# Residual add followed by RMS normalisation with a gamma scale

A Trainium2 kernel in Tile, and a series of changes to it. Each change is traced through the code, then its result is given.

The kernel splits 65536 rows into 74 tiles of 3, 5 and then 7 rows per partition and runs hand-written sync, vector and scalar programs inside one critical section. The sync engine loads `x` into one of two `z` buffers and the residual into overlapping parts of `r_area`, and stores finished tiles. The vector engine adds the residual in two parts, takes reciprocals and scales by `gamma_tile`, while the scalar engine squares and accumulates rows and takes the square root. Tiles 3 to 72 run in `Fori` loops of two tiles per iteration on the vector and scalar engines, and the last tile is handled in four pieces. Counting semaphores per tile parity (`x_in`, `r_in`, `add_a`, `rms_a`, `done`, `s_out` and others) order the engines, and GPSIMD clears them at the end.

## The reference

~~~python
import numpy as np
def setup_inputs():
    batch, seq, dim = 32, 2048, 2048
    return {
        "x": np.random.randn(batch, seq, dim).astype(np.float32),
        "residual": np.random.randn(batch, seq, dim).astype(np.float32),
        "gamma": np.ones(dim, dtype=np.float32),
        "eps": np.float32(1e-6),
    }
def reference(x: np.ndarray, residual: np.ndarray, gamma: np.ndarray,
              eps: float) -> np.ndarray:
    z = x + residual
    rms = np.sqrt(np.mean(z ** 2, axis=-1, keepdims=True) + eps)
    return (z / rms * gamma).astype(np.float32)
import numpy as _np_drawn
_drawn = setup_inputs
def setup_inputs():
    _np_drawn.random.seed(128762925)
    return _drawn()
~~~

## The kernel

This version passes the check below.

~~~python
from contextlib import ExitStack
import concourse.bass as bass
import concourse.tile as tile
from concourse import bass_utils, mybir
from concourse._compat import with_exitstack
@with_exitstack
def kernel_body(
    ctx: ExitStack,
    tc: tile.TileContext,
    x: bass.AP,
    residual: bass.AP,
    gamma: bass.AP,
    eps: float,
    out: bass.AP,
):
    nc = tc.nc
    P = nc.NUM_PARTITIONS
    fp32 = mybir.dt.float32
    Act = mybir.ActivationFunctionType
    mult = mybir.AluOpType.mult
    x_f = x.flatten_outer_dims()
    r_f = residual.flatten_outer_dims()
    o_f = out.flatten_outer_dims()
    n_rows, D = x_f.shape
    R = 7
    STEP = 4
    U = 16
    lead = [3, 5]
    n_full = (n_rows // P - sum(lead)) // R
    sizes = lead + [R] * n_full
    starts = [0]
    for k in sizes:
        starts.append(starts[-1] + P * k)
    assert starts[-1] == n_rows
    n_tiles = len(sizes)
    last = n_tiles - 1
    LO = 3
    n_iter = (last - LO) // 2
    HI = LO + 2 * n_iter
    assert n_iter >= 1
    def rows(t, i):
        k = sizes[i]
        return t[starts[i] : starts[i] + P * k, :].rearrange("(p r) m -> p r m", r=k)
    inv_d = 1.0 / float(D)
    def sb(name, shape):
        return ctx.enter_context(nc.sbuf_tensor(name, shape, fp32))
    def ps(name, shape):
        return ctx.enter_context(nc.psum_tensor(name, shape, fp32))
    sems = []
    def sem(name):
        sems.append(ctx.enter_context(nc.semaphore(name)))
        return sems[-1]
    ctx.enter_context(tc.tile_critical())
    z = [sb(f"z{p}", [P, R, D]) for p in range(2)]
    r_area = sb("r_area", [P, R + STEP, D])
    eps_tile = sb("eps_tile", [P, 1])
    ssq = [[sb(f"ssq{p}{h}", [P, 4]) for h in range(2)] for p in range(2)]
    rms = [[sb(f"rms{p}{h}", [P, 4]) for h in range(2)] for p in range(2)]
    rstd = [[sb(f"rstd{p}{h}", [P, 4]) for h in range(2)] for p in range(2)]
    tail_ssq = sb("tail_ssq", [P, R])
    tail_rms = sb("tail_rms", [P, R])
    tail_rstd = sb("tail_rstd", [P, R])
    sq_junk = ps("sq_junk", [P, D])
    gamma_tile = ps("gamma_tile", [P, D])
    names = ["x_in", "r_in", "s_out", "add_a", "add_b", "rms_a", "rms_b", "done"]
    ev = {k: [sem(f"{k}{p}") for p in range(2)] for k in names}
    x_tail = [sem(f"x_tail{k}") for k in range(4)]
    g_in = sem("g_in")
    dve = sem("dve_own")
    act = sem("act_own")
    s_tail = sem("s_tail")
    fin = sem("fin")
    tail_ev = {k: sem(f"tail_{k}") for k in ("add", "rms", "done")}
    tail = [(0, 2), (2, 4), (4, 6), (6, 7)]
    def entry(i):
        if i == 0:
            return R + STEP - sizes[0]
        return 0 if i % 2 else STEP
    def parts(i):
        if i == 0:
            return [(0, 2), (2, sizes[0])]
        k = sizes[i] if i < 2 else R
        return [(STEP, k), (0, STEP)] if i % 2 else [(0, R - STEP), (R - STEP, R)]
    class Turn:
        def __init__(self, i, it=None):
            self.i, self.it, self.p = i, it, i % 2
        def at(self, d):
            n = ((self.i + d) // 2 + 1) * U
            return n if self.it is None else self.it * (U // 2) + n
        def wait(self, eng, kind, d=0):
            eng.wait_ge(ev[kind][(self.i + d) % 2], self.at(d))
    def inc(ins, kind, i):
        return ins.then_inc(ev[kind][i % 2], U)
    def load_x(sp, t, d=0):
        i = t.i + d
        inc(sp.dma_start(out=z[i % 2][:, : sizes[i], :], in_=rows(x_f, i)), "x_in", i)
    def load_r(sp, t, d=0):
        i = t.i + d
        e = entry(i)
        inc(
            sp.dma_start(out=r_area[:, e : e + sizes[i], :], in_=rows(r_f, i)),
            "r_in",
            i,
        )
    def sp_turn(sp, t):
        i = t.i
        t.wait(sp, "done", -1)
        inc(
            sp.dma_start(out=rows(o_f, i - 1), in_=z[(i - 1) % 2][:, : sizes[i - 1], :]),
            "s_out",
            i - 1,
        )
        if i == last:
            return
        t.wait(sp, "add_a")
        load_r(sp, t, 1)
        t.wait(sp, "s_out", -1)
        if i + 1 == last:
            for k, (a, b) in enumerate(tail):
                sp.dma_start(
                    out=z[last % 2][:, a:b, :], in_=rows(x_f, last)[:, a:b, :]
                ).then_inc(x_tail[k], U)
        else:
            load_x(sp, t, 1)
    def add(v, i, a, b):
        e = entry(i)
        s = z[i % 2][:, a:b, :]
        return v.tensor_add(out=s, in0=s, in1=r_area[:, e + a : e + b, :])
    def scale(v, i, a, b, rs, c=0):
        for g in range(a, b):
            s = z[i % 2][:, g, :]
            ins = v.scalar_tensor_tensor(
                out=s,
                in0=s,
                scalar=rs[:, c + g - a : c + g - a + 1],
                in1=gamma_tile[:, :],
                op0=mult,
                op1=mult,
            )
        return ins
    def dve_turn(v, t, own):
        i, p = t.i, t.p
        t.wait(v, "x_in")
        t.wait(v, "r_in")
        (a0, b0), (a1, b1) = parts(i)
        inc(add(v, i, a0, b0), "add_a", i)
        inc(add(v, i, a1, b1), "add_b", i)
        for h, (a, b) in enumerate(parts(i)):
            n = b - a
            t.wait(v, "rms_a" if h == 0 else "rms_b")
            v.reciprocal(out=rstd[p][h][:, :n], in_=rms[p][h][:, :n]).then_inc(dve, U)
            v.wait_ge(dve, own(i, h))
            ins = scale(v, i, a, b, rstd[p][h])
        inc(ins, "done", i)
    class Chain:
        def __init__(self, eng, s):
            self.eng, self.s, self.n, self.base = eng, s, 0, None
        def wait(self):
            if self.n:
                self.eng.wait_ge(self.s, self.n if self.base is None else self.base + self.n)
        def next(self, ins):
            ins.then_inc(self.s, 1)
            self.n += 1
    def act_part(s, chain, src, a, b, sq, rm):
        for g in range(a, b):
            if g > a:
                chain.wait()
            chain.next(
                s.activation(
                    out=sq_junk[:, :],
                    in_=src[:, g, :],
                    func=Act.Square,
                    accum_out=sq[:, g - a : g - a + 1],
                )
            )
        chain.wait()
        return s.activation(
            out=rm, in_=sq[:, : b - a], func=Act.Sqrt, bias=eps_tile[:, :], scale=inv_d
        )
    def act_turn(s, t, chain):
        i, p = t.i, t.p
        for h, (a, b) in enumerate(parts(i)):
            chain.wait()
            t.wait(s, "add_a" if h == 0 else "add_b")
            inc(
                act_part(s, chain, z[p], a, b, ssq[p][h], rms[p][h][:, : b - a]),
                "rms_a" if h == 0 else "rms_b",
                i,
            )
    stage = r_area[:, 5:7, :].rearrange("p r m -> p (r m)")
    stage = stage.rearrange("p (a b) -> p a b", a=16)[:, :, : D // 16]
    def sync_program(sp):
        load_x(sp, Turn(0))
        load_r(sp, Turn(0))
        sp.wait_ge(tail_ev["add"], 1)
        for q in range(4):
            sp.dma_start(
                out=stage[32 * q : 32 * q + 1],
                in_=gamma.partition_broadcast(1).rearrange("p (a b) -> p a b", a=16),
            ).then_inc(g_in, U)
        load_r(sp, Turn(1))
        load_x(sp, Turn(1))
        for i in range(1, n_tiles):
            sp_turn(sp, Turn(i))
        for k, (a, b) in enumerate(tail):
            sp.wait_ge(tail_ev["done"], k + 1)
            sp.dma_start(
                out=rows(o_f, last)[:, a:b, :], in_=z[last % 2][:, a:b, :]
            ).then_inc(s_tail, U)
    def vector_program(v):
        v.memset(eps_tile[:, :], float(eps))
        v.memset(stage, 0.0).then_inc(tail_ev["add"], 1)
        v.wait_ge(g_in, 4 * U)
        v.stream_shuffle(gamma_tile[:, :].rearrange("p (a b) -> p a b", a=16), stage, [0] * 32)
        for i in range(LO):
            dve_turn(v, Turn(i), lambda i, h: (2 * i + h + 1) * U)
        with v.Fori(0, 2 * n_iter, 2) as it:
            for i in range(LO, LO + 2):
                dve_turn(v, Turn(i, it), lambda i, h: it * (2 * U) + (2 * i + h + 1) * U)
        for i in range(HI, last):
            dve_turn(v, Turn(i), lambda i, h: (2 * i + h + 1) * U)
        base = 2 * last * U
        t = Turn(last)
        t.wait(v, "r_in")
        def tail_scale(k):
            a, b = tail[k]
            v.wait_ge(tail_ev["rms"], k + 1)
            v.reciprocal(out=tail_rstd[:, a:b], in_=tail_rms[:, a:b]).then_inc(dve, U)
            v.wait_ge(dve, base + (k + 1) * U)
            scale(v, last, a, b, tail_rstd, a).then_inc(tail_ev["done"], 1)
        for k, (a, b) in enumerate(tail):
            v.wait_ge(x_tail[k], U)
            add(v, last, a, b).then_inc(tail_ev["add"], 1)
            if k:
                tail_scale(k - 1)
        tail_scale(len(tail) - 1)
    def scalar_program(s):
        chain = Chain(s, act)
        for i in range(LO):
            act_turn(s, Turn(i), chain)
        with s.Fori(0, 2 * n_iter, 2) as it:
            n = chain.n
            chain.base = it * R
            for i in range(LO, LO + 2):
                act_turn(s, Turn(i, it), chain)
            assert chain.n - n == 2 * R
        chain.base = None
        chain.n = n + 2 * R * n_iter
        for i in range(HI, last):
            act_turn(s, Turn(i), chain)
        for k, (a, b) in enumerate(tail):
            chain.wait()
            s.wait_ge(tail_ev["add"], k + 2)
            act_part(
                s, chain, z[last % 2], a, b, tail_ssq[:, a:b], tail_rms[:, a:b]
            ).then_inc(tail_ev["rms"], 1)
    sync_program(nc.sync)
    vector_program(nc.vector)
    scalar_program(nc.scalar)
    nc.gpsimd.wait_ge(ev["s_out"][(last - 1) % 2], ((last - 1) // 2 + 1) * U)
    nc.gpsimd.wait_ge(s_tail, U * len(tail))
    ids = [a.num for a in sems]
    assert ids == list(range(ids[0], ids[0] + len(ids)))
    nc.gpsimd.sem_clear(range(ids[0], ids[-1] + 1))
_INS = ['x', 'residual', 'gamma', 'eps']
_OUTS = [((32, 2048, 2048), 'float32')]
_NUMBERS = {'eps': 9.999999974752427e-07}
def kernel(**inputs):
    import numpy as _np
    import concourse.bacc as _bacc
    import concourse.tile as _tile
    from concourse import mybir as _mybir
    from concourse.bass_utils import run_bass_kernel_spmd as _run
    nc = _bacc.Bacc("TRN2", target_bir_lowering=False, num_devices=1)
    arrays, args = {}, []
    for name in _INS:
        if name in _NUMBERS:
            args.append(_NUMBERS[name])
            continue
        a = _np.ascontiguousarray(inputs[name])
        if a.dtype.kind in "iu":
            a = a.astype(_np.int64)
        arrays[f"in_{name}_dram"] = a
        args.append(nc.dram_tensor(f"in_{name}_dram", a.shape, _mybir.dt.from_np(a.dtype), kind="ExternalInput").ap())
    for i, (shape, dtype) in enumerate(_OUTS):
        dt = _mybir.dt.from_np(_np.dtype(dtype))
        args.append(nc.dram_tensor(f"out_{i}_dram", shape, dt, kind="ExternalOutput").ap())
    with _tile.TileContext(nc) as tc:
        kernel_body(tc, *args)
    r = _run(nc, [arrays], core_ids=[0])
    got = tuple(r.results[0][f"out_{i}_dram"] for i in range(len(_OUTS)))
    return got[0]
~~~

## The check

Each version is built for the chip and then run in the instruction-level simulator with its race detector on. The run must end, and the outputs must be finite and agree with the reference within bounds. A version can fail by a data race (a PSUM bank conflict among them), a semaphore race, a deadlock, NaN or inf, wrong values, a read of memory that it has not written, or a refusal by the build. The simulator fills memory that was never written with NaN and refuses most reads of bytes that still belong to an earlier tile. Tile gives a tile its slot at its first write; tiles of one tag take their slots in the order in which the code first writes them, while other ready work may be reordered; a deadlock over slots is found when the kernel is built.

## Change 1, to the kernel above

~~~diff
--- before.py
+++ after.py
@@ -41,6 +41,7 @@
     def rows(t, i):
         k = sizes[i]
         return t[starts[i] : starts[i] + P * k, :].rearrange("(p r) m -> p r m", r=k)
+    r_full = r_f[starts[2] :, :].rearrange("(n p r) m -> n p r m", p=P, r=R)
     inv_d = 1.0 / float(D)
     def sb(name, shape):
         return ctx.enter_context(nc.sbuf_tensor(name, shape, fp32))
@@ -69,7 +70,6 @@
     dve = sem("dve_own")
     act = sem("act_own")
     s_tail = sem("s_tail")
-    fin = sem("fin")
     tail_ev = {k: sem(f"tail_{k}") for k in ("add", "rms", "done")}
     tail = [(0, 2), (2, 4), (4, 6), (6, 7)]
     def entry(i):
@@ -98,7 +98,10 @@
         i = t.i + d
         e = entry(i)
         inc(
-            sp.dma_start(out=r_area[:, e : e + sizes[i], :], in_=rows(r_f, i)),
+            sp.dma_start(
+                out=r_area[:, e : e + sizes[i], :],
+                in_=rows(r_f, i) if t.it is None else r_full[t.it + (i - 2)],
+            ),
             "r_in",
             i,
         )
@@ -182,6 +185,8 @@
         for h, (a, b) in enumerate(parts(i)):
             chain.wait()
             t.wait(s, "add_a" if h == 0 else "add_b")
+            if h == 0 and i > 0:
+                load_r(s, t, 1)
             inc(
                 act_part(s, chain, z[p], a, b, ssq[p][h], rms[p][h][:, : b - a]),
                 "rms_a" if h == 0 else "rms_b",
@@ -238,15 +243,15 @@
         chain = Chain(s, act)
         for i in range(LO):
             act_turn(s, Turn(i), chain)
-        with s.Fori(0, 2 * n_iter, 2) as it:
+        with s.Fori(0, 2 * (n_iter - 1), 2) as it:
             n = chain.n
             chain.base = it * R
             for i in range(LO, LO + 2):
                 act_turn(s, Turn(i, it), chain)
             assert chain.n - n == 2 * R
         chain.base = None
-        chain.n = n + 2 * R * n_iter
-        for i in range(HI, last):
+        chain.n = n + 2 * R * (n_iter - 1)
+        for i in range(HI - 2, last):
             act_turn(s, Turn(i), chain)
         for k, (a, b) in enumerate(tail):
             chain.wait()
~~~

The change adds a `load_r` call to `act_turn`, gives `load_r` a loop-dependent source `r_full`, removes `fin`, and moves two scalar turns out of the loop. Two things are to be checked: whether each residual tile is written into `r_area` by one DMA that raises `r_in` once, and whether the scalar engine's loop and straight-line turns cover every tile with `chain.n` matching `act`.

`sp_turn` keeps `t.wait(sp, "add_a")` and `load_r(sp, t, 1)`, and `act_turn` now also calls `load_r(s, t, 1)` after its own `add_a` wait for every `i > 0`. At `i = 1` both engines wait for odd `add_a` at 16 and then issue a DMA of tile 2's residual into rows 4 to 10 of `r_area`, one on the SP queue and one on the ACT queue. Only the vector engine waits on `r_in`, so neither DMA waits for the other. Two writes of the same bytes are unordered, which is a data race at the first tile that both load.

The harm is more than identical bytes written twice. Even `r_in` stands at 16 after tile 0 and receives 32 more, reaching 48. Tile 4's threshold is 48, so its wait can pass before its own residual has landed.

The scalar turns hold: 34 iterations take tiles 3 to 70, `range(71, 73)` takes the other two, and `chain.n` is 15 + 14 * 34 = 491, the number of squares issued by then.

Verdict: it fails with a data race.

Result: the version failed with a data race.

~~~text
RaceCondition: Single-core race (core 0)
WRITE(r_area) without proper synchronization with prior op WRITE(r_area) that updates r_in0 to 32, but this WRITE only waited on r_in0 >= 16. Both are SDMA packets (numbered per (queue, engine) ring, over the whole run, in the order their producers registered them): prior is packets on HWDGE queue of SP (qSPDynamicHW) engines 0,1,2,3,4,5,6,7,8,9,10,11,12,13,14,15 (#9 on engine 0); current is packets on HWDGE queue of Activation (qActDynamicHW) engines 0,1,2,3,4,5,6,7,8,9,10,11,12,13,14,15 (#0 on engine 0): different DMA queues, and nothing but a waited semaphore orders packets across queues. R [cut]
[cut]
~~~

## Change 2, to the kernel above

~~~diff
--- before.py
+++ after.py
@@ -41,6 +41,7 @@
     def rows(t, i):
         k = sizes[i]
         return t[starts[i] : starts[i] + P * k, :].rearrange("(p r) m -> p r m", r=k)
+    r_full = r_f[starts[2] :, :].rearrange("(n p r) m -> n p r m", p=P, r=R)
     inv_d = 1.0 / float(D)
     def sb(name, shape):
         return ctx.enter_context(nc.sbuf_tensor(name, shape, fp32))
@@ -69,7 +70,6 @@
     dve = sem("dve_own")
     act = sem("act_own")
     s_tail = sem("s_tail")
-    fin = sem("fin")
     tail_ev = {k: sem(f"tail_{k}") for k in ("add", "rms", "done")}
     tail = [(0, 2), (2, 4), (4, 6), (6, 7)]
     def entry(i):
@@ -98,7 +98,10 @@
         i = t.i + d
         e = entry(i)
         inc(
-            sp.dma_start(out=r_area[:, e : e + sizes[i], :], in_=rows(r_f, i)),
+            sp.dma_start(
+                out=r_area[:, e : e + sizes[i], :],
+                in_=rows(r_f, i) if t.it is None else r_full[t.it + (i - 2)],
+            ),
             "r_in",
             i,
         )
@@ -112,8 +115,6 @@
         )
         if i == last:
             return
-        t.wait(sp, "add_a")
-        load_r(sp, t, 1)
         t.wait(sp, "s_out", -1)
         if i + 1 == last:
             for k, (a, b) in enumerate(tail):
@@ -182,6 +183,8 @@
         for h, (a, b) in enumerate(parts(i)):
             chain.wait()
             t.wait(s, "add_a" if h == 0 else "add_b")
+            if h == 0 and i > 0:
+                load_r(s, t, 1)
             inc(
                 act_part(s, chain, z[p], a, b, ssq[p][h], rms[p][h][:, : b - a]),
                 "rms_a" if h == 0 else "rms_b",
@@ -238,7 +241,7 @@
         chain = Chain(s, act)
         for i in range(LO):
             act_turn(s, Turn(i), chain)
-        with s.Fori(0, 2 * n_iter, 2) as it:
+        with s.Fori(0, 2 * (n_iter - 1), 2) as it:
             n = chain.n
             chain.base = it * R
             for i in range(LO, LO + 2):
~~~

The change moves the per-turn residual load from the sync engine to `act_turn`, indexes it through `r_full`, removes `fin`, and runs the scalar loop one iteration fewer. Two things are to be checked: whether the scalar loop and the turns in `range(HI, last)` together cover every tile before `last`, and whether `chain.n` after the loop equals the count that `act` has reached.

`n_rows // P` is 512, so `n_full` is 72, `last` is 73, `n_iter` is 35 and `HI` is 73. The scalar `Fori` now makes 34 iterations, tiles 3 to 70, and `range(HI, last)` is empty. Tiles 71 and 72 get no scalar turn, while the vector loop still makes 35 iterations and visits both.

Before the loop the scalar engine issues 3 + 5 + 7 = 15 squares, and the loop adds 34 * 14 = 476, so `act` reaches 491. `chain.n` is set to 15 + 14 * 35 = 505. The first tail piece begins with `chain.wait()` for 505, and the squares that would raise `act` stand behind that wait on the same engine.

The vector engine performs the adds of tile 71, whose residual scalar turn 70 loaded, and then waits for odd `rms_a` at (71 // 2 + 1) * 16 = 576. The odd tiles 1 to 69 supplied 35 * 16 = 560. In turn 72 the sync engine waits for odd `done` at 576, and GPSIMD waits for even `s_out` at 592. The count stops the scalar engine and the missing turns stop the vector engine, so the program deadlocks.

Verdict: it deadlocks.

Result: the version deadlocked.

~~~text
DeadlockException: Deadlock detected!
simulate(): machine quiescent with 5 timeline(s) still parked — deadlock:
  Core 0: ACT waits for an instruction of its own.
  The program has branches, so an instruction said to be still to come may never run.
  Core 0: ACT is stuck at I-638 (EventSemaphore, just before kernel.py:170): act_own (Sem122) is 491 and must be >= 505. ACT I-639 (Activation, kernel.py:170) would add 1, but comes 1 instruction after this wait, on the same engine; 6 more instructions would add to it.
  Core 0: DVE is stuck at I-429 (EventSemaphore, just before kernel.py:152): rms_a1 (Sem111) is 560 and must be >= 576. Everything found on this core that adds to it has run; ACT I-578 (Activation, kernel.py:178) is the last in program order.
[cut]
~~~

## Change 3, to the kernel above

~~~diff
--- before.py
+++ after.py
@@ -41,6 +41,7 @@
     def rows(t, i):
         k = sizes[i]
         return t[starts[i] : starts[i] + P * k, :].rearrange("(p r) m -> p r m", r=k)
+    r_full = r_f[starts[2] :, :].rearrange("(n p r) m -> n p r m", p=P, r=R)
     inv_d = 1.0 / float(D)
     def sb(name, shape):
         return ctx.enter_context(nc.sbuf_tensor(name, shape, fp32))
@@ -69,7 +70,6 @@
     dve = sem("dve_own")
     act = sem("act_own")
     s_tail = sem("s_tail")
-    fin = sem("fin")
     tail_ev = {k: sem(f"tail_{k}") for k in ("add", "rms", "done")}
     tail = [(0, 2), (2, 4), (4, 6), (6, 7)]
     def entry(i):
@@ -98,7 +98,10 @@
         i = t.i + d
         e = entry(i)
         inc(
-            sp.dma_start(out=r_area[:, e : e + sizes[i], :], in_=rows(r_f, i)),
+            sp.dma_start(
+                out=r_area[:, e : e + sizes[i], :],
+                in_=rows(r_f, i) if t.it is None else r_full[t.it + (i - 2)],
+            ),
             "r_in",
             i,
         )
@@ -238,7 +241,7 @@
         chain = Chain(s, act)
         for i in range(LO):
             act_turn(s, Turn(i), chain)
-        with s.Fori(0, 2 * n_iter, 2) as it:
+        with s.Fori(0, 2 * (n_iter - 1), 2) as it:
             n = chain.n
             chain.base = it * R
             for i in range(LO, LO + 2):
~~~

The change gives `load_r` an `r_full` source for loop turns, removes `fin`, and shortens the scalar engine's `Fori` by one iteration. Two things are to be checked: whether the value given to `chain.n` after the loop is one that `act` reaches, and whether the scalar turns supply `rms_a` and `rms_b` for every tile that the vector engine processes.

The first three tiles hold 3, 5 and 7 rows per partition, so the scalar engine issues 15 squares ahead of its loop. The shortened `Fori` makes `n_iter - 1` = 34 iterations of 14 squares, which brings `act` to 491. The line after it still sets `chain.n = n + 2 * R * n_iter`, which is 15 + 14 * 35 = 505. `range(HI, last)` is `range(73, 73)`, so the next scalar instruction is the tail's `chain.wait()` for 505. The 14 missing increments could come only from squares behind that wait on the same engine.

The 34 iterations cover tiles 3 to 70, so nothing posts `rms_a` or `rms_b` for tiles 71 and 72. The vector loop still makes 35 iterations. After the adds of tile 71 it waits for odd `rms_a` at 36 * 16 = 576, and 560 was posted.

The sync engine still loads residuals, always with `it` unset, so `r_full` is never picked. It reaches turn 72 and waits there for odd `done` at 576, which the vector engine owes. GPSIMD waits for the stores behind that. All four are parked.

Verdict: it deadlocks.

Result: the version deadlocked.

~~~text
DeadlockException: Deadlock detected!
simulate(): machine quiescent with 5 timeline(s) still parked — deadlock:
  Core 0: ACT waits for an instruction of its own.
  The program has branches, so an instruction said to be still to come may never run.
  Core 0: ACT is stuck at I-778 (EventSemaphore, just before kernel.py:172): act_own (Sem122) is 491 and must be >= 505. ACT I-779 (Activation, kernel.py:172) would add 1, but comes 1 instruction after this wait, on the same engine; 6 more instructions would add to it.
  Core 0: DVE is stuck at I-573 (EventSemaphore, just before kernel.py:154): rms_a1 (Sem111) is 560 and must be >= 576. Everything found on this core that adds to it has run; ACT I-719 (Activation, kernel.py:180) is the last in program order.
[cut]
~~~

## Change 4, to the kernel above

~~~diff
--- before.py
+++ after.py
@@ -69,7 +69,6 @@
     dve = sem("dve_own")
     act = sem("act_own")
     s_tail = sem("s_tail")
-    fin = sem("fin")
     tail_ev = {k: sem(f"tail_{k}") for k in ("add", "rms", "done")}
     tail = [(0, 2), (2, 4), (4, 6), (6, 7)]
     def entry(i):
@@ -238,15 +237,15 @@
         chain = Chain(s, act)
         for i in range(LO):
             act_turn(s, Turn(i), chain)
-        with s.Fori(0, 2 * n_iter, 2) as it:
+        with s.Fori(0, 2 * (n_iter - 1), 2) as it:
             n = chain.n
             chain.base = it * R
             for i in range(LO, LO + 2):
                 act_turn(s, Turn(i, it), chain)
             assert chain.n - n == 2 * R
         chain.base = None
-        chain.n = n + 2 * R * n_iter
-        for i in range(HI, last):
+        chain.n = n + 2 * R * (n_iter - 1)
+        for i in range(HI - 2, last):
             act_turn(s, Turn(i), chain)
         for k, (a, b) in enumerate(tail):
             chain.wait()
~~~

The change removes the semaphore `fin` and runs the scalar engine's last two loop turns as straight-line turns after a shorter `Fori`. Two things are to be checked: whether the shortened loop and `range(HI - 2, last)` visit each tile exactly once with the right semaphore thresholds, and whether `chain.n` set after the loop equals the count on `act` at that point.

`last` is 73, `n_iter` is 35 and `HI` is 73. The scalar engine takes tiles 0 to 2 straight, then `Fori(0, 2 * (n_iter - 1), 2)` runs `it` = 0, 2, ..., 66 with `i` = 3 and 4, which is tiles 3 to 70. `range(HI - 2, last)` is `range(71, 73)`, so every tile before the last is visited once. In the loop `at` gives `it * 8` plus the straight threshold. At `it = 66`, `i = 4` that is 528 + 48 = 576, equal to (70 // 2 + 1) * 16. Straight turn 71 waits for odd `add_a` at 576 and turn 72 for even `add_a` at 592, the counts that the unchanged vector loop posts for those tiles. Parity, `parts` and the `ssq` and `rms` buffers depend only on `i % 2` here.

Only squares raise `act`. There are 3 + 5 + 7 = 15 before the loop and 14 in each of 34 iterations, which makes 491. `chain.n = n + 2 * R * (n_iter - 1)` is also 491, and the two straight turns carry it to 505 for the tail.

`fin` appears in no wait or increment.

Verdict: it passes the check.

Result: the version passed the check.

## Change 5, on top of change 4

This one passes the check and is taken as given; a later change starts from it.

~~~diff
--- before.py
+++ after.py
@@ -41,6 +41,7 @@
     def rows(t, i):
         k = sizes[i]
         return t[starts[i] : starts[i] + P * k, :].rearrange("(p r) m -> p r m", r=k)
+    r_full = r_f[starts[2] :, :].rearrange("(n p r) m -> n p r m", p=P, r=R)
     inv_d = 1.0 / float(D)
     def sb(name, shape):
         return ctx.enter_context(nc.sbuf_tensor(name, shape, fp32))
@@ -57,6 +58,8 @@
     ssq = [[sb(f"ssq{p}{h}", [P, 4]) for h in range(2)] for p in range(2)]
     rms = [[sb(f"rms{p}{h}", [P, 4]) for h in range(2)] for p in range(2)]
     rstd = [[sb(f"rstd{p}{h}", [P, 4]) for h in range(2)] for p in range(2)]
+    zeros = sb("zeros", [P, 1536])
+    least = sb("least", [P, 8])
     tail_ssq = sb("tail_ssq", [P, R])
     tail_rms = sb("tail_rms", [P, R])
     tail_rstd = sb("tail_rstd", [P, R])
@@ -69,6 +72,7 @@
     dve = sem("dve_own")
     act = sem("act_own")
     s_tail = sem("s_tail")
+    spare = sem("spare")
     tail_ev = {k: sem(f"tail_{k}") for k in ("add", "rms", "done")}
     tail = [(0, 2), (2, 4), (4, 6), (6, 7)]
     def entry(i):
@@ -97,7 +101,10 @@
         i = t.i + d
         e = entry(i)
         inc(
-            sp.dma_start(out=r_area[:, e : e + sizes[i], :], in_=rows(r_f, i)),
+            sp.dma_start(
+                out=r_area[:, e : e + sizes[i], :],
+                in_=rows(r_f, i) if t.it is None else r_full[t.it + (i - 2)],
+            ),
             "r_in",
             i,
         )
@@ -111,8 +118,6 @@
         )
         if i == last:
             return
-        t.wait(sp, "add_a")
-        load_r(sp, t, 1)
         t.wait(sp, "s_out", -1)
         if i + 1 == last:
             for k, (a, b) in enumerate(tail):
@@ -151,6 +156,14 @@
             v.wait_ge(dve, own(i, h))
             ins = scale(v, i, a, b, rstd[p][h])
         inc(ins, "done", i)
+        if i >= LO:
+            v.wait_ge(spare, i - LO + 1 if t.it is None else t.it + (i - LO + 1))
+            v.tensor_reduce(
+                out=least[:, :],
+                in_=zeros[:, :].unsqueeze(1).to_broadcast([P, 8, 1536]),
+                op=mybir.AluOpType.min,
+                axis=mybir.AxisListType.X,
+            ).then_inc(spare, 1)
     class Chain:
         def __init__(self, eng, s):
             self.eng, self.s, self.n, self.base = eng, s, 0, None
@@ -181,6 +194,8 @@
         for h, (a, b) in enumerate(parts(i)):
             chain.wait()
             t.wait(s, "add_a" if h == 0 else "add_b")
+            if h == 0 and i > 0:
+                load_r(s, t, 1)
             inc(
                 act_part(s, chain, z[p], a, b, ssq[p][h], rms[p][h][:, : b - a]),
                 "rms_a" if h == 0 else "rms_b",
@@ -209,6 +224,7 @@
     def vector_program(v):
         v.memset(eps_tile[:, :], float(eps))
         v.memset(stage, 0.0).then_inc(tail_ev["add"], 1)
+        v.memset(zeros[:, :], 0.0).then_inc(spare, 1)
         v.wait_ge(g_in, 4 * U)
         v.stream_shuffle(gamma_tile[:, :].rearrange("p (a b) -> p a b", a=16), stage, [0] * 32)
         for i in range(LO):
@@ -219,6 +235,7 @@
         for i in range(HI, last):
             dve_turn(v, Turn(i), lambda i, h: (2 * i + h + 1) * U)
         base = 2 * last * U
+        v.wait_ge(spare, last - LO + 1)
         t = Turn(last)
         t.wait(v, "r_in")
         def tail_scale(k):
~~~

## Change 6, on top of change 5

~~~diff
--- before.py
+++ after.py
@@ -235,7 +235,6 @@
         for i in range(HI, last):
             dve_turn(v, Turn(i), lambda i, h: (2 * i + h + 1) * U)
         base = 2 * last * U
-        v.wait_ge(spare, last - LO + 1)
         t = Turn(last)
         t.wait(v, "r_in")
         def tail_scale(k):
~~~

The change removes the vector engine's wait for `spare` to reach `last - LO + 1` before the last tile. Two things are to be checked: whether the final `tensor_reduce` increment of `spare` is ordered before the GPSIMD `sem_clear` without that wait, and whether no later instruction relies on that wait for the contents of `least` or `zeros`.

`spare` receives 1 from the memset of `zeros` and 1 from each of the 70 reduces of tiles 3 to 72, so it ends at 71. Every reduce first waits for the count left by its predecessor, up to 70. Only the 71st increment now has no waiter. Behind that reduce the vector queue holds the last tile's four adds, four reciprocals and seven `scalar_tensor_tensor` instructions, and the last of each piece raises `tail_ev["done"]`. The Trainium skill's PSUM page gives the VectorE queue as strict FIFO, so these increments are posted behind the reduce's. The sync engine waits for `done` at 1 to 4 before the four tail stores, those raise `s_tail` to 64, and GPSIMD waits for `U * len(tail)` = 64 before `sem_clear`. The last `spare` increment therefore precedes the clear.

`least` is read by no instruction, and its repeated writes are ordered by the waits in front of each reduce, which remain. `zeros` is written once and only the reduces read it. The tail works on `z`, `r_area`, `gamma_tile` and its own small buffers, so nothing there used the wait.

Verdict: it passes the check.

Result: the version passed the check.

## Change 7, on top of change 4

This one passes the check and is taken as given; some later changes start from it.

~~~diff
--- before.py
+++ after.py
@@ -41,6 +41,7 @@
     def rows(t, i):
         k = sizes[i]
         return t[starts[i] : starts[i] + P * k, :].rearrange("(p r) m -> p r m", r=k)
+    r_full = r_f[starts[2] :, :].rearrange("(n p r) m -> n p r m", p=P, r=R)
     inv_d = 1.0 / float(D)
     def sb(name, shape):
         return ctx.enter_context(nc.sbuf_tensor(name, shape, fp32))
@@ -57,6 +58,7 @@
     ssq = [[sb(f"ssq{p}{h}", [P, 4]) for h in range(2)] for p in range(2)]
     rms = [[sb(f"rms{p}{h}", [P, 4]) for h in range(2)] for p in range(2)]
     rstd = [[sb(f"rstd{p}{h}", [P, 4]) for h in range(2)] for p in range(2)]
+    scratch = sb("scratch", [P, 1024])
     tail_ssq = sb("tail_ssq", [P, R])
     tail_rms = sb("tail_rms", [P, R])
     tail_rstd = sb("tail_rstd", [P, R])
@@ -69,6 +71,7 @@
     dve = sem("dve_own")
     act = sem("act_own")
     s_tail = sem("s_tail")
+    pool = sem("pool_own")
     tail_ev = {k: sem(f"tail_{k}") for k in ("add", "rms", "done")}
     tail = [(0, 2), (2, 4), (4, 6), (6, 7)]
     def entry(i):
@@ -97,7 +100,10 @@
         i = t.i + d
         e = entry(i)
         inc(
-            sp.dma_start(out=r_area[:, e : e + sizes[i], :], in_=rows(r_f, i)),
+            sp.dma_start(
+                out=r_area[:, e : e + sizes[i], :],
+                in_=rows(r_f, i) if t.it is None else r_full[t.it + (i - 2)],
+            ),
             "r_in",
             i,
         )
@@ -111,8 +117,6 @@
         )
         if i == last:
             return
-        t.wait(sp, "add_a")
-        load_r(sp, t, 1)
         t.wait(sp, "s_out", -1)
         if i + 1 == last:
             for k, (a, b) in enumerate(tail):
@@ -181,6 +185,8 @@
         for h, (a, b) in enumerate(parts(i)):
             chain.wait()
             t.wait(s, "add_a" if h == 0 else "add_b")
+            if h == 0 and i > 0:
+                load_r(s, t, 1)
             inc(
                 act_part(s, chain, z[p], a, b, ssq[p][h], rms[p][h][:, : b - a]),
                 "rms_a" if h == 0 else "rms_b",
@@ -256,6 +262,12 @@
     sync_program(nc.sync)
     vector_program(nc.vector)
     scalar_program(nc.scalar)
+    nc.gpsimd.memset(scratch[:, :], 0.0).then_inc(pool, 1)
+    with nc.gpsimd.Fori(0, 3000, 8) as it:
+        for k in range(8):
+            nc.gpsimd.wait_ge(pool, it + (k + 1))
+            nc.gpsimd.memset(scratch[:, :], 0.0).then_inc(pool, 1)
+    nc.gpsimd.wait_ge(pool, 3001)
     nc.gpsimd.wait_ge(ev["s_out"][(last - 1) % 2], ((last - 1) // 2 + 1) * U)
     nc.gpsimd.wait_ge(s_tail, U * len(tail))
     ids = [a.num for a in sems]
~~~

## Change 8, on top of change 4

~~~diff
--- before.py
+++ after.py
@@ -41,6 +41,7 @@
     def rows(t, i):
         k = sizes[i]
         return t[starts[i] : starts[i] + P * k, :].rearrange("(p r) m -> p r m", r=k)
+    r_full = r_f[starts[2] :, :].rearrange("(n p r) m -> n p r m", p=P, r=R)
     inv_d = 1.0 / float(D)
     def sb(name, shape):
         return ctx.enter_context(nc.sbuf_tensor(name, shape, fp32))
@@ -111,8 +112,6 @@
         )
         if i == last:
             return
-        t.wait(sp, "add_a")
-        load_r(sp, t, 1)
         t.wait(sp, "s_out", -1)
         if i + 1 == last:
             for k, (a, b) in enumerate(tail):
@@ -181,6 +180,8 @@
         for h, (a, b) in enumerate(parts(i)):
             chain.wait()
             t.wait(s, "add_a" if h == 0 else "add_b")
+            if h == 0 and i > 0:
+                load_r(s, t, 1)
             inc(
                 act_part(s, chain, z[p], a, b, ssq[p][h], rms[p][h][:, : b - a]),
                 "rms_a" if h == 0 else "rms_b",
~~~

The change moves the per-turn residual load from the sync engine to `act_turn` and defines the view `r_full`, with the body of `load_r` unchanged. Two things are to be checked: whether the rows that `load_r` reads inside the scalar `Fori` advance with the loop variable, and whether the `add_a` wait ahead of each load protects the `r_area` rows it overwrites.

`load_r` still reads `in_=rows(r_f, i)` with `i = t.i + d`, and `rows` indexes `starts` and `sizes` with that Python integer. Inside the scalar `Fori` the body is written once, for `t.i` = 3 and 4. The two loads there name the rows of tiles 4 and 5, with no term in `it`. `r_full` is defined but never used.

The loop makes 34 iterations, so tiles 4 to 71 are to be loaded by it. Only the first iteration fetches the right rows. In every later one the even tile receives tile 4's residual and the odd tile receives tile 5's. Tiles 6 to 71, 66 of the 74, are added to foreign rows. Tiles 2, 3, 72 and 73 come from straight turns and are right.

The synchronisation gives no sign of it. Each load follows the `add_a` wait of tile i, when rows 4 to 6 of `r_area` have been read and the other target rows were freed by the previous tile's `add_b`. `r_in` rises by 16 per tile as the vector engine expects. The program ends with wrong sums, and so wrong normalised values, in most of the output.

Verdict: it gives wrong values.

Result: the version gave wrong values.

~~~text
output 0 (32, 2048, 2048): relative error 9.500e-01 (under 2e-2 is asked for); farthest at (28, 658, 567): -2.8836352825164795 for 2.7154884338378906
~~~

## Change 9, on top of change 7

~~~diff
--- before.py
+++ after.py
@@ -263,7 +263,7 @@
     vector_program(nc.vector)
     scalar_program(nc.scalar)
     nc.gpsimd.memset(scratch[:, :], 0.0).then_inc(pool, 1)
-    with nc.gpsimd.Fori(0, 3000, 8) as it:
+    with nc.gpsimd.Fori(0, 3400, 8) as it:
         for k in range(8):
             nc.gpsimd.wait_ge(pool, it + (k + 1))
             nc.gpsimd.memset(scratch[:, :], 0.0).then_inc(pool, 1)
~~~

The change raises the bound of the GPSIMD memset loop from 3000 to 3400 and keeps the closing wait on `pool` at 3001. Two things are to be checked: whether every increment of `pool`, including the loop's last, is ordered before `sem_clear`, and whether the waits inside the loop stay matched to the increments of `pool` over the longer range.

The first memset raises `pool` to 1. The loop now makes 3400 / 8 = 425 iterations of 8 memsets, so `pool` ends at 1 + 3400 = 3401. The closing `nc.gpsimd.wait_ge(pool, 3001)` is satisfied 400 increments earlier. Inside the loop each memset waits for `it + (k + 1)`, and the last one, at `it = 3392` and `k = 7`, waits for 3400. That consumes every increment but the one it makes itself.

After the loop GPSIMD waits for even `s_out` and for `s_tail`. Both are raised by the sync engine's stores, and those do not depend on `scratch` or `pool`, so they say nothing about the last memset. The Trainium skill's PSUM page says that the sequencer waits for earlier engine instructions only to be dispatched, not to complete. Program order on GPSIMD therefore does not place `sem_clear` behind the memset's completion. Its increment may land after the clear and leave `pool` at 1, a semaphore race on `pool`.

The in-loop thresholds stay matched over the longer range, because both sides grow by 8 per iteration.

Verdict: it fails with a semaphore race.

Result: the version failed with a semaphore race.

~~~text
SemaphoreRace: Pool (I-748) clears semaphore 124:pool_own from 3401 to 0 but is not ordered after these increments of it, which may then land after it:
  Pool (I-742) (incremented it to 3401)
~~~

## Change 10, on top of change 7

~~~diff
--- before.py
+++ after.py
@@ -263,11 +263,10 @@
     vector_program(nc.vector)
     scalar_program(nc.scalar)
     nc.gpsimd.memset(scratch[:, :], 0.0).then_inc(pool, 1)
-    with nc.gpsimd.Fori(0, 3000, 8) as it:
+    with nc.gpsimd.Fori(0, 3400, 8) as it:
         for k in range(8):
             nc.gpsimd.wait_ge(pool, it + (k + 1))
             nc.gpsimd.memset(scratch[:, :], 0.0).then_inc(pool, 1)
-    nc.gpsimd.wait_ge(pool, 3001)
     nc.gpsimd.wait_ge(ev["s_out"][(last - 1) % 2], ((last - 1) // 2 + 1) * U)
     nc.gpsimd.wait_ge(s_tail, U * len(tail))
     ids = [a.num for a in sems]
~~~

The change raises the bound of the GPSIMD memset loop from 3000 to 3400 and removes the closing wait on `pool`. Two things are to be checked: whether the in-loop thresholds `it + (k + 1)` stay matched to the increments of `pool` over the longer range, and whether the last memset's increment is ordered before `sem_clear`.

Inside the loop the wait is `it + (k + 1)`. The memset ahead of the loop supplies 1 and every pass of `k` supplies one more, so at any `it` and `k` the increments issued so far are exactly `it + k + 1`. This stays true for 425 iterations; the last pass, `it = 3392` and `k = 7`, waits for 3400. The chain itself neither stalls nor runs ahead.

The memset of that last pass raises `pool` from 3400 to 3401. With the closing wait deleted no instruction waits for 3401. What stands between that memset and `sem_clear` are the waits on even `s_out` and on `s_tail`. The sync engine's stores raise those, and they depend on the vector and scalar engines, never on `scratch`.

`sem_clear` sits on the same GPSIMD stream, but a sequencer instruction waits only until earlier engine instructions are dispatched, not until they complete. Nothing in the program puts the last increment before the clear; only timing would. The increment can land afterwards and leave a stale 1, so `pool` is cleared in a semaphore race.

Verdict: it fails with a semaphore race.

Result: the version failed with a semaphore race.

~~~text
SemaphoreRace: Pool (I-747) clears semaphore 124:pool_own from 3401 to 0 but is not ordered after these increments of it, which may then land after it:
  Pool (I-742) (incremented it to 3401)
~~~

## Change 11, on top of change 7

~~~diff
--- before.py
+++ after.py
@@ -58,7 +58,7 @@
     ssq = [[sb(f"ssq{p}{h}", [P, 4]) for h in range(2)] for p in range(2)]
     rms = [[sb(f"rms{p}{h}", [P, 4]) for h in range(2)] for p in range(2)]
     rstd = [[sb(f"rstd{p}{h}", [P, 4]) for h in range(2)] for p in range(2)]
-    scratch = sb("scratch", [P, 1024])
+    scratch = sb("scratch", [P, 2, 1024])
     tail_ssq = sb("tail_ssq", [P, R])
     tail_rms = sb("tail_rms", [P, R])
     tail_rstd = sb("tail_rstd", [P, R])
~~~

The change doubles `scratch` to shape `[P, 2, 1024]`, so each GPSIMD memset covers both halves. Two things are to be checked: whether the larger `scratch` fits in the SBUF space left beside `z`, `r_area` and the small buffers, and whether the unchanged `scratch[:, :]` memsets and their `pool` chain remain valid on the three-dimensional buffer.

Per partition the two `z` tensors hold 2 * 7 * 2048 fp32 values, 114688 bytes, and `r_area` holds 11 * 2048, 90112 bytes. Together they take 204800. SBUF has 224 KiB per partition, of which 16 KiB are kept for DMA descriptors, so about 212,800 bytes are usable and about 8,000 remain. `eps_tile` and the twelve `[P, 4]` tensors are allocated ahead of `scratch` and use at least 196 bytes of that.

`scratch` now asks for 2 * 1024 * 4 = 8192 bytes, where it asked for 4096. At most about 7,800 are free, so the allocation at the line of `scratch` fails and nothing after it is built. The three tail buffers would have needed at least a further 84 bytes.

The uses of the buffer would have been unaffected. `scratch[:, :]` indexes the first two dimensions and leaves the third whole, so each memset names all 2048 values of a partition. The `pool` chain counts instructions, 3001 of them, and does not depend on their size. The space alone decides, and the build refuses the kernel.

Verdict: the build refuses it.

Result: the version was refused by the build.

~~~text
AssertionError: ran out of SBUF while allocating tensor scratch (dt.float32[128, 2, 1024]); need 8192B, have 7632B (base=221712, top=229344)
  line 300, in kernel: kernel_body(tc, *args)
  line 61, in kernel_body: scratch = sb("scratch", [P, 2, 1024])
  line 47, in sb: return ctx.enter_context(nc.sbuf_tensor(name, shape, fp32))
~~~
